# A change to a kernel

A Trainium2 kernel in raw Bass. Each change is traced through the code before it is run; then its result is given, and at the end why.

## The inputs

From the reference program:

~~~python
D_MODEL = 1024
BATCH = 1
SEQ = 256
DEPTH = 2
N_MIXERS = 2
N_DIFF = (DEPTH + 1) // 2
N_RET = DEPTH // 2
DA_HEADS = 8
DA_HEAD_DIM = 64
DA_V_DIM = 2 * DA_HEAD_DIM
Q_BLOCK = 128
RET_HEADS = 4
RET_DK = 256
RET_DV = 512
RET_CHUNK = 128
N_EXPERTS = 64
TOP_K = 8
N_GROUPS = 8
TOPK_GROUPS = 4
EXPERT_FF = 256
SHARED_FF = 256
ROUTED_SCALE = 2.5
DISPATCH_BLOCK = 128
EPS = 1e-6
kernel_name = "hybrid_diffattn_retnet_moe_adaln"
_drawn_inputs = setup_inputs
def setup_inputs(seed: int = 0) -> dict:
    key = jax.random.key(seed)
    ks = jax.random.split(key, 25)
    D, F, SF, E = D_MODEL, EXPERT_FF, SHARED_FF, N_EXPERTS
    nrm = lambda k, shape, s: jax.random.normal(k, shape, jnp.float32) * s
    gain = lambda k, shape: 1.0 + 0.02 * jax.random.normal(k, shape, jnp.float32)
    ret_in = 2 * RET_HEADS * RET_DK + 2 * RET_HEADS * RET_DV
    return {
        "x": nrm(ks[0], (BATCH, SEQ, D), 1.0),
        "c": nrm(ks[1], (BATCH, D), 1.0),
        "norm_mix": gain(ks[2], (DEPTH, D)),
        "norm_ffn": gain(ks[3], (DEPTH, D)),
        "ada_w": nrm(ks[4], (DEPTH, D, 6 * D), 0.5 * D ** -0.5),
        "ada_b": nrm(ks[5], (DEPTH, 6 * D), 0.02),
        "da_w_in": nrm(ks[6], (N_DIFF, D, 6 * DA_HEADS * DA_HEAD_DIM), D ** -0.5),
        "da_w_out": nrm(ks[7], (N_DIFF, DA_HEADS * DA_V_DIM, D), (DA_HEADS * DA_V_DIM) ** -0.5),
        "da_lq1": nrm(ks[8], (N_DIFF, DA_HEAD_DIM), 0.1),
        "da_lk1": nrm(ks[9], (N_DIFF, DA_HEAD_DIM), 0.1),
        "da_lq2": nrm(ks[10], (N_DIFF, DA_HEAD_DIM), 0.1),
        "da_lk2": nrm(ks[11], (N_DIFF, DA_HEAD_DIM), 0.1),
        "da_subln": gain(ks[12], (N_DIFF, DA_V_DIM)),
        "ret_w_in": nrm(ks[13], (N_RET, D, ret_in), D ** -0.5),
        "ret_w_out": nrm(ks[14], (N_RET, RET_HEADS * RET_DV, D), (RET_HEADS * RET_DV) ** -0.5),
        "ret_gn": gain(ks[15], (N_RET, RET_HEADS * RET_DV)),
        "router_w": nrm(ks[16], (DEPTH, D, E), D ** -0.5),
        "router_b": nrm(ks[17], (DEPTH, E), 0.01),
        "exp_w1": nrm(ks[18], (DEPTH, E, D, F), D ** -0.5),
        "exp_w3": nrm(ks[19], (DEPTH, E, D, F), D ** -0.5),
        "exp_w2": nrm(ks[20], (DEPTH, E, F, D), F ** -0.5),
        "sh_w1": nrm(ks[21], (DEPTH, D, SF), D ** -0.5),
        "sh_w3": nrm(ks[22], (DEPTH, D, SF), D ** -0.5),
        "sh_w2": nrm(ks[23], (DEPTH, SF, D), SF ** -0.5),
        "final_norm": gain(ks[24], (D,)),
    }
def setup_inputs(seed=0):
    import zlib
    import numpy as np
    out = dict(_drawn_inputs(seed))
    spreads = {}
    factors = {'da_lk1': 4.382, 'da_lq2': 4.776, 'ret_gn': 6.727, 'final_norm': 2.847}
    for name, (base, spread) in spreads.items():
        noise = np.random.default_rng([zlib.crc32(name.encode()), seed]).standard_normal(out[name].shape)
        drawn = base * np.exp(spread * noise) if base else spread * noise
        out[name] = __import__('jax').numpy.asarray(drawn.astype(out[name].dtype))
    for name, factor in factors.items():
        out[name] = (out[name] * factor).astype(out[name].dtype)
    return out
~~~

## The kernel

This version passes the check below. Parts that the changes do not touch are left out, as marked.

~~~python
import math
from contextlib import ExitStack
import concourse.bass as bass
from concourse import mybir
F32 = mybir.dt.float32
BF16 = mybir.dt.bfloat16
I32 = mybir.dt.int32
ALU = mybir.AluOpType
ACT = mybir.ActivationFunctionType
AX_X = mybir.AxisListType.X
P = 128
EPS = 1e-6
# ... lines 13 to 15 left out
DA_HEADS, DA_DH = 8, 64
RET_HEADS, RET_DK = 4, 256
# ... lines 18 to 28 stand in the diff
    order += [("expert", 0, i) for i in range(192)]
    order += [("mix_in", 1, i) for i in range(24)] + [("mix_out", 1, i) for i in range(8)]
# ... lines 31 to 34 left out
def trunk(nc, x, c, norm_mix, norm_ffn, ada_w, ada_b, da_w_in, da_w_out, da_lq1, da_lk1, da_lq2, da_lk2,
          da_subln, ret_w_in, ret_w_out, ret_gn, router_w, router_b, exp_w1, exp_w3, exp_w2,
          sh_w1, sh_w3, sh_w2, final_norm, out):
    _, T, D = x.shape
    TC, KD = T // P, D // P
    E = router_w.shape[2]
    PAIRS = E // 2
    NH = D // 512
    LAM_INIT = 0.8 - 0.6 * math.exp(-0.3 * 0)
    DEPTH = 2
    DA_ITEMS = 2 * DA_HEADS
    order, MOE0 = plan_stream()
# ... lines 47 to 49 left out
    with ExitStack() as ctx:
        def sb(name, shape, dt=F32):
            return ctx.enter_context(nc.sbuf_tensor(name, shape, dt))
        def sem(name):
            return ctx.enter_context(nc.semaphore(name))
        ring = sb("ring", [P, RING * TW])
        X = sb("X", [P, TC, D])
        HH = sb("HH", [P, 2 * TC * D])
        h = HH[:, 0:TC * D].rearrange("p (c d) -> p c d", c=TC)
        hT = HH[:, TC * D:].rearrange("p (k t) -> p k t", k=KD)
        mods = sb("mods", [P, 6, D])
        arena = sb("arena", [P, 12288])
# ... lines 62 to 68 left out
        before = sb("before", [P, GROUPS, GROUPS])
# ... lines 70 to 72 left out
        lsum = sb("lsum", [P, 2])
        lexp = sb("lexp", [P, 2])
        nlam = sb("nlam", [P, 1])
        subg = sb("subg", [P, 1])
        subs = sb("subs", [P, 1])
        gn = sb("gn", [P, 16])
        rw = sb("rw", [P, DEPTH, KD, E])
        rb = sb("rb", [P, DEPTH, E])
        soft = sb("soft", [P, 3, 2 * DA_HEADS, 2])
        decay = sb("decay", [P, RET_HEADS, T])
        ret_s = sb("ret_s", [P, T + P])
        ss = sb("ss", [P, 16])
# ... lines 85 to 100 stand in the diff
        ret_v = arena[:, 4096:8192].rearrange("p (c d) -> p c d", c=TC)
# ... lines 102 to 108 stand in the diff
        y = arena[:, 4096:5632].bitcast(BF16).rearrange("p (r d) -> p r d", r=3)
        S = arena[:, 5632:5760].bitcast(BF16)
# ... lines 111 to 137 left out
        npass = arena[0:1, 8692:8724].bitcast(I32)
# ... lines 139 to 150 stand in the diff
            sem(n) for n in ("sumsq", "meansq", "root", "h_ready", "h_turned", "hT_ready"))
        proj_done, proj_out = sem("proj_done"), sem("proj_out")
        scored, s_ready, exp_done, a_ready, a_turned, aT_ready, pv_done, o_ready = (
            sem(n) for n in ("scored", "s_ready", "exp_done", "a_ready", "a_turned", "aT_ready", "pv_done", "o_ready"))
        o_meansq, o_root, o_normed, o_turned, oT_ready = (
            sem(n) for n in ("o_meansq", "o_root", "o_normed", "o_turned", "oT_ready"))
        o_sumsq = sem("o_sumsq")
        lam_sums, lam_exp = sem("lam_sums"), sem("lam_exp")
        decay_arg, decay_exp, decay_ready = sem("decay_arg"), sem("decay_exp"), sem("decay_ready")
        out_done, x_new = sem("out_done"), sem("x_new")
        part_hi, rest_ready, part_mid, parts_ready = (sem(n) for n in ("part_hi", "rest_ready", "part_mid", "parts_ready"))
        logits_done, scores_ready, chosen_ready, ranks_done, route_ready = (
            sem(n) for n in ("logits_done", "scores_ready", "chosen_ready", "ranks_done", "route_ready"))
        sh_up, sh_silu, sh_ready, sh_down = (sem(n) for n in ("sh_up", "sh_silu", "sh_ready", "sh_down"))
        U = [{n: sem(f"{n}{l}") for n in (
# ... lines 166 to 195 left out
        def _(sp):
# ... lines 197 to 201 left out
            at = 0
            for l in range(DEPTH):
# ... lines 204 to 206 left out
                with sp.Fori(0, PAIRS // 2) as it:
                    for t in range(RING):
# ... lines 209 to 212 left out
                        if t % 3 < 2:
                            sp.dma_start(tile_in(n), w.rearrange("o (p k) n -> p (o k) n", k=KD)).then_inc(landed[n % RING], 16)
                        else:
                            sp.dma_start(tile_out(n), w.rearrange("o (p b) n -> p (o b) n", b=2)).then_inc(landed[n % RING], 16)
                at = MOE0[l] + 3 * E
        @block.gpsimd
        def _(pool):
            steps = [0]
            def step(ins):
# ... lines 222 to 229 stand in the diff
            step(nc.gpsimd.memset(upper[:, :], 1.0))
            step(nc.gpsimd.affine_select(out=upper[:, :], in_=upper[:, :], compare_op=ALU.is_gt, fill=0.0, base=0,
                                         pattern=[[1, P]], channel_multiplier=-1))
# ... lines 233 to 236 left out
            step(nc.gpsimd.affine_select(out=dist[:, :], in_=dist[:, :], compare_op=ALU.is_ge, fill=FAR, base=T - P,
                                         pattern=[[-1, T]], channel_multiplier=1))
# ... lines 239 to 242 left out
            step(nc.gpsimd.memset(before[:, :, :], 1.0))
# ... lines 244 to 270 stand in the diff
                u = U[l]
# ... lines 272 to 297 left out
        def _(act):
            act.dma_start(cT[:, :], c.rearrange("o (p k) -> p (o k)", k=KD)).then_inc(c_in, 16)
            act.dma_start(X[:, :, :], x[0].rearrange("(c p) d -> p c d", p=P)).then_inc(x_in, 16)
# ... lines 301 to 333 stand in the diff
                for tc in range(TC):
                    if n == 0:
                        act.wait_ge(x_in, 16)
                    nc.scalar.activation(h[:, tc, :], X[:, tc, :], ACT.Square, accum_out=ss[:, tc:tc + 1]
                                         ).then_inc(sumsq, 1)
                act.wait_ge(meansq, n + 1)
                nc.scalar.activation(rs[:, 0:TC], ss[:, 0:TC], ACT.Sqrt).then_inc(root, 1)
                norms[0] += 1
            def evict_hT():
                n = norms[0] - 1
                for m in range(4):
# ... lines 345 to 350 stand in the diff
                src = banks[3 + proj[0] % 4][:, :].rearrange("p (m t) -> p m t", m=2)
                if func is None:
                    nc.scalar.copy(dst, src).then_inc(proj_out, 1)
                else:
                    nc.scalar.activation(dst, src, func).then_inc(proj_out, 1)
                proj[0] += 1
                release(1)
# ... lines 358 to 361 left out
            def moe(l):
                norm_stats()
                evict_hT()
                nc.scalar.copy(parts[:, :, 0, :], h).then_inc(part_hi, 1)
                act.wait_ge(rest_ready, l + 1)
                nc.scalar.copy(parts[:, :, 1, :], h).then_inc(part_mid, 1)
# ... lines 368 to 379 left out
                with act.Fori(0, PAIRS) as q:
                    n = act.value_load(npass[0:1, bass.ds(q, 1)], min_val=1, max_val=4)
                    with act.Fori(0, n) as i:
                        g = act.snap(unit, min_val=0, max_val=127)
                        act.wait_ge(u["gathered"], g * 2 + 1)
                        nc.scalar.copy(xg[:, 0:4, :], banks[2][:, :].rearrange("p (k n) -> p k n", k=4)).then_inc(u["xg_lo"], 1)
# ... lines 386 to 388 left out
                        nc.scalar.copy(ehT, banks[2][:, 0:256].rearrange("p (b n) -> p b n", b=2)).then_inc(u["ehT_ready"], 1)
                        for hf in range(NH):
                            act.wait_ge(u[f"down{hf}"], g + 1)
                            nc.scalar.copy(y[:, 0, 512 * hf:512 * hf + 512], banks[hf][:, :]).then_inc(u["y_hi"], 1)
                        for hf in range(NH):
                            act.wait_ge(u[f"bank{hf}_read"], g + 2)
                            nc.scalar.copy(y[:, 1, 512 * hf:512 * hf + 512], y_rest[:, hf, :]).then_inc(u["y_mid"], 1)
                        act.reg_add(unit, unit, 1)
            def evict_aT(n):
                act.wait_ge(a_turned, n + 1)
# ... lines 399 to 418 stand in the diff
                                         bias=soft[:, 0, n, m:m + 1], accum_out=soft[:, 1, n, m:m + 1]).then_inc(exp_done, 1)
# ... lines 420 to 425 stand in the diff
                act.wait_ge(o_turned, m + 1)
                nc.scalar.activation(da_oT[:, 2 * m:2 * m + 2, :], banks[m][:, :].rearrange("p (k t) -> p k t", k=2),
                                     ACT.Copy, scale=subs[:, 0:1]).then_inc(oT_ready, 1)
# ... lines 429 to 443 left out
            for n in range(2 * RET_HEADS):
                hd, qb = n // 2, n % 2
                act.wait_ge(pv_done, DA_ITEMS + n + 1)
# ... lines 447 to 450 left out
                nc.scalar.copy(ret_o[:, qb, hd, :], banks[5 + n % 2][:, :]).then_inc(o_ready, 1)
# ... lines 452 to 460 left out
                act.dma_start(out[0, P * tc:P * (tc + 1), :], h[:, tc, :]).then_inc(written, 16)
# ... lines 462 to 476 stand in the diff
                for m in range(4):
# ... lines 478 to 484 left out
                pe.wait_ge(hT_ready, 4 * norms[0])
            proj = [0]
            def project(l, i, token_major):
                n = where["mix_in", l, i]
                arrived(pe, n)
                if proj[0] >= 4:
                    pe.wait_ge(proj_out, proj[0] - 3)
                bank, w = banks[3 + proj[0] % 4], tile_in(n)
                for m in range(2):
                    for k in range(KD):
                        tokens, columns = hT[:, k, P * m:P * m + P], w[:, k, P * m:P * m + P]
                        a, b = (tokens, w[:, k, :]) if token_major else (columns, hT[:, k, :])
                        ins = nc.tensor.matmul(bank[:, 256 * m:256 * m + 256], a, b, start=(k == 0), stop=(k == KD - 1))
                ins.then_inc(proj_done, 1)
                proj[0] += 1
            def mix_out(l, tiles, src):
                for i in range(tiles):
# ... lines 502 to 505 left out
                    for b in range(2):
                        for tc in range(TC):
                            for hf in range(NH):
                                ins = nc.tensor.matmul(banks[4 + NH * tc + hf][:, :], src[:, 2 * i + b, P * tc:P * tc + P],
                                                       w[:, b, 512 * hf:512 * hf + 512], start=(i == 0 and b == 0),
                                                       stop=(i == tiles - 1 and b == 1), skip_group_check=True)
# ... lines 512 to 517 stand in the diff
                                               start=(k == 0), stop=(k == KD - 1))
# ... lines 519 to 556 left out
                with pe.Fori(0, PAIRS // 2) as it:
                    for pair in range(2):
# ... lines 559 to 565 left out
                        with pe.Fori(0, n):
# ... lines 567 to 609 left out
                            for hf in range(NH):
# ... lines 611 to 617 left out
                                ins.then_inc(u["down0" if hf == 0 else "down1"], 1)
# ... lines 619 to 621 left out
                pe.wait_ge(u["y_ready"], total * 2 + 1)
# ... lines 623 to 638 stand in the diff
                    pe.wait_ge(s_ready, n - 1)
                for m in range(2):
                    ins = nc.tensor.matmul(banks[1 + 2 * (n % 2) + m][:, 0:P * (1 + qb)],
                                           qT[64 * m:64 * m + 64, hd, P * qb:P * qb + P],
                                           kT[64 * m:64 * m + 64, hd, 0:P * (1 + qb)], start=True, stop=True)
                ins.then_inc(scored, 1)
# ... lines 645 to 661 stand in the diff
            for n in range(DA_ITEMS):
                if n + 1 < DA_ITEMS:
                    scores(n + 1)
# ... lines 665 to 671 stand in the diff
                    for tc in range(TC):
                        ins = nc.tensor.transpose(banks[m][:, T * hh + P * tc:T * hh + P * tc + P], da_o[:, tc, 2 * m + hh, :], ident[:, :])
                ins.then_inc(o_turned, 1)
            pe.wait_ge(oT_ready, 4)
            mix_out(0, 4, da_oT)
            moe(0)
            turn_h()
            for i in range(24):
                project(1, i, token_major=(8 <= i < 16))
            pe.wait_ge(proj_out, 36)
            def ret_scores(hd):
                if hd >= 2:
                    pe.wait_ge(s_ready, DA_ITEMS + hd - 1)
                bank = banks[hd % 2]
# ... lines 686 to 691 left out
            def ret_attend(hd):
                pe.wait_ge(s_ready, DA_ITEMS + hd + 1)
                v = [ret_v[:, jb, 512 * hd:512 * hd + 512] for jb in range(2)]
                if hd >= 1:
                    pe.wait_ge(o_ready, DA_ITEMS + 2 * hd - 1)
# ... lines 697 to 718 left out
        def _(dve):
            steps = [0]
            def step(ins):
                ins.then_inc(dve_step, 1)
                steps[0] += 1
# ... lines 724 to 761 stand in the diff
                                                         in1=gain, op0=ALU.mult, op1=ALU.mult)
                    if n == 4:
                        ins.then_inc(h_ready, 1)
                if n < 4:
                    step(ins)
# ... lines 767 to 772 stand in the diff
                        ins = nc.vector.tensor_tensor(h[:, tc, 512 * hf:512 * hf + 512], banks[4 + NH * tc + hf][:, :],
                                                      mods[:, gate, 512 * hf:512 * hf + 512], ALU.mult)
                step(ins)
                nc.vector.tensor_tensor(X[:, :, :], X[:, :, :], h, ALU.add).then_inc(x_new, 1)
            def moe(l):
                dve.wait_ge(x_new, 1 + 2 * l)
                norm(3)
                dve.wait_ge(h_turned, 4 * norms[0])
                dve.wait_ge(part_hi, l + 1)
                nc.vector.tensor_tensor(h, h, parts[:, :, 0, :], ALU.subtract).then_inc(rest_ready, 1)
                dve.wait_ge(rest_ready, l + 1)
# ... lines 784 to 789 stand in the diff
                        ins = nc.vector.max(top[:, tc * GROUPS + gr, :], choice[:, tc, 8 * gr:8 * gr + 8])
# ... lines 791 to 848 left out
                with dve.Fori(0, PAIRS) as q:
                    n = dve.value_load(npass[0:1, bass.ds(q, 1)], min_val=1, max_val=4)
                    with dve.Fori(0, n):
# ... lines 852 to 862 left out
                        nc.vector.scalar_tensor_tensor(out=eh.rearrange("p b n -> p n b"),
                                                       in0=banks[1][:, 256:512].rearrange("p (n b) -> p n b", b=2),
                                                       scalar=w_slot, in1=sg[:, 0:256].rearrange("p (n b) -> p n b", b=2),
                                                       op0=ALU.mult, op1=ALU.mult).then_inc(u["eh_ready"], 1)
                        dve.wait_ge(u["combined"], g + 1)
                        nc.vector.tensor_copy(S, banks[3][:, 0:T]).then_inc(u["S_ready"], 1)
                        for hf in range(NH):
                            dve.wait_ge(u["y_hi"], g * 2 + hf + 1)
                            nc.vector.tensor_tensor(y_rest[:, hf, :], banks[hf][:, :], y[:, 0, 512 * hf:512 * hf + 512],
                                                    ALU.subtract).then_inc(u[f"bank{hf}_read"], 1)
                        for hf in range(NH):
                            dve.wait_ge(u["y_mid"], g * 2 + hf + 1)
                            nc.vector.tensor_tensor(y[:, 2, 512 * hf:512 * hf + 512], y_rest[:, hf, :],
                                                    y[:, 1, 512 * hf:512 * hf + 512], ALU.subtract).then_inc(u["y_ready"], 1)
                        dve.reg_add(unit, unit, 1)
# ... lines 878 to 885 stand in the diff
                step(nc.vector.reciprocal(soft[:, 2, n, :], soft[:, 1, n, :]))
                step(nc.vector.tensor_tensor(soft[:, 2, n, 1:2], soft[:, 2, n, 1:2], nlam[:, :], ALU.mult))
                if n >= 2:
                    dve.wait_ge(a_turned, n - 1)
                step(nc.vector.tensor_scalar(da_a[:, n % 2, 0:W], da_s[:, n % 2, 0, 0:W], soft[:, 2, n, 0:1], None, ALU.mult))
                nc.vector.scalar_tensor_tensor(out=da_a[:, n % 2, 0:W], in0=da_s[:, n % 2, 1, 0:W], scalar=soft[:, 2, n, 1:2],
# ... lines 892 to 900 stand in the diff
                slope = 2.0 ** (-8.0 * (hd + 1) / DA_HEADS)
# ... lines 902 to 905 left out
                for m in range(2):
                    ins = nc.vector.scalar_tensor_tensor(out=sn[:, m, :], in0=dist[:, T - W:T], scalar=-8.0 * slope,
                                                         in1=banks[1 + 2 * (n % 2) + m][:, 0:W], op0=ALU.mult, op1=ALU.add)
# ... lines 909 to 921 stand in the diff
            step(ins)
            step(nc.vector.tensor_reduce(ss[:, :], da_sq.rearrange("p c h d -> p (c h) d"), AX_X, ALU.add))
            nc.vector.tensor_scalar(ss[:, :], ss[:, :], 1.0 / P, EPS, ALU.mult, ALU.add).then_inc(o_meansq, 1)
            dve.wait_ge(o_root, 1)
            step(nc.vector.reciprocal(rs[:, :], rs[:, :]))
# ... lines 927 to 933 stand in the diff
            norm(0)
            dve.wait_ge(decay_ready, 1)
            for hd in range(RET_HEADS):
                dve.wait_ge(scored, DA_ITEMS + hd + 1)
                if hd >= 1:
                    dve.wait_ge(pv_done, DA_ITEMS + 2 * hd)
                nc.vector.scalar_tensor_tensor(out=ret_s[:, 0:T], in0=banks[hd % 2][:, 0:T], scalar=RET_DK ** -0.5,
                                               in1=decay[:, hd, :], op0=ALU.mult, op1=ALU.mult)
                nc.vector.scalar_tensor_tensor(out=ret_s[:, T:T + P], in0=banks[hd % 2][:, T:T + P], scalar=RET_DK ** -0.5,
                                               in1=decay[:, hd, 0:P], op0=ALU.mult, op1=ALU.mult).then_inc(s_ready, 1)
            dve.wait_ge(o_sumsq, 2 * RET_HEADS)
            nc.vector.tensor_scalar(ss[:, 0:8], ss[:, 0:8], 1.0 / 512, EPS, ALU.mult, ALU.add).then_inc(o_meansq, 1)
            dve.wait_ge(o_root, 2)
            step(nc.vector.reciprocal(rs[:, 0:8], rs[:, 0:8]))
            dve.wait_ge(o_ready, DA_ITEMS + 2 * RET_HEADS)
# ... lines 949 to 983 left out
~~~

## The check

Each version is built for the chip and then run in the instruction-level simulator with its race detector on. The run must end, and the outputs must be finite and agree with the reference within bounds. A version can fail by a data race, a semaphore race, a deadlock, NaN or inf, wrong values, a read of memory that it has not written, or a refusal by the build. The simulator fills memory that was never written with NaN and refuses most reads of bytes that still belong to an earlier tile.

## Change 1, to the kernel above

~~~diff
--- before.py
+++ after.py
@@ -18,11 +18,11 @@
 GROUPS, TOPG, TOPK = 8, 4, 8
 ROUTED_SCALE = 2.5
 FAR = 1e30
+LATER = [(0, 3), (0, 4), (0, 5)] + [(1, s) for s in range(6)]
+LATER_AT = [0, 1, 2, 4, 6, 9, 11, 13, 15]
 def plan_stream():
-    order = [("ada", 0, i) for i in range(24)]
-    for s in range(6):
-        order += [("mix_in", 0, 2 * s), ("mix_in", 0, 2 * s + 1)]
-        order += [("ada", 1, 4 * s + q) for q in range(4)]
+    order = [("ada", 0, i) for i in range(12)] + [("mix_in", 0, i) for i in range(12)]
+    order += [("ada", l, 4 * s + q) for l, s in LATER for q in range(4)]
     order += [("mix_out", 0, i) for i in range(4)]
     order += [("shared", 0, i) for i in range(3)] + [("pad",)] * 2
     moe = {0: len(order)}
@@ -85,16 +85,22 @@
         rs = sb("rs", [P, 16])
         banks = [ctx.enter_context(nc.psum_tensor(f"bank{i}", [P, 512], F32)) for i in range(8)]
         mod_dram = nc.dram_tensor("mod_dram", [DEPTH, 6, D], F32, kind="Internal").ap()
-        mrow = arena[:, 6144:7680].rearrange("p (s n) -> p s n", s=6)
-        brow = arena[:, 7680:9216].rearrange("p (s n) -> p s n", s=6)
-        nrow = arena[:, 9216:9728].rearrange("p (i n) -> p i n", i=2)
-        lvec = arena[:, 9728:9984].rearrange("p (i n) -> p i n", i=4)
-        lprod = arena[:, 9984:10112].rearrange("p (i n) -> p i n", i=2)
+        mrow0 = arena[:, 6144:6912].rearrange("p (s n) -> p s n", s=3)
+        brow0 = arena[:, 6912:7680].rearrange("p (s n) -> p s n", s=3)
+        nrow0 = arena[:, 7680:7936].rearrange("p (s n) -> p s n", s=1)
+        mrow = HH[:, 0:2304].rearrange("p (s n) -> p s n", s=9)
+        browA = HH[:, 2304:3072].rearrange("p (s n) -> p s n", s=3)
+        nrowA = HH[:, 3072:3328].rearrange("p (s n) -> p s n", s=1)
+        browB = arena[:, 8192:9728].rearrange("p (s n) -> p s n", s=6)
+        nrowB = arena[:, 9728:10240].rearrange("p (s n) -> p s n", s=2)
+        spread_q = arena[:, 0:512].rearrange("p (q m) -> p q m", q=4)
+        lvec = arena[:, 11264:11520].rearrange("p (i n) -> p i n", i=4)
+        lprod = arena[:, 11520:11648].rearrange("p (i n) -> p i n", i=2)
         qT = arena[:, 0:2048].rearrange("p (k t) -> p k t", k=8)
         kT = arena[:, 2048:4096].rearrange("p (k t) -> p k t", k=8)
         da_v = arena[:, 4096:6144].rearrange("p (c d) -> p c d", c=TC)
         da_o = arena[:, 6144:8192].rearrange("p (c h d) -> p c h d", c=TC, h=DA_HEADS)
-        da_oT = arena[:, 8192:10240].rearrange("p (h t) -> p h t", h=DA_HEADS)
+        da_oT = arena[:, 0:2048].rearrange("p (h t) -> p h t", h=DA_HEADS)
         da_s = arena[:, 10240:11264].rearrange("p (b m k) -> p b m k", b=2, m=2)
         da_a = arena[:, 11264:11776].rearrange("p (b k) -> p b k", b=2)
         da_aT = arena[:, 11776:12288].rearrange("p (b k q) -> p b k q", b=2, k=2)
@@ -102,7 +108,7 @@
         ret_sg = arena[:, 8192:12288].rearrange("p (c t) -> p c t", c=16)
         ret_yT = arena[:, 0:4096].rearrange("p (c t) -> p c t", c=16)
         ret_o = HH[:, :].rearrange("p (c h d) -> p c h d", c=TC, h=RET_HEADS)
-        da_sq = arena[:, 0:2048].rearrange("p (c h d) -> p c h d", c=TC, h=DA_HEADS)
+        da_sq = arena[:, 2048:4096].rearrange("p (c h d) -> p c h d", c=TC, h=DA_HEADS)
         ret_junk = cb.rearrange("p k m -> p (k m)").bitcast(BF16)
         parts = arena[:, 0:3072].bitcast(BF16).rearrange("p (c r d) -> p c r d", c=TC, r=3)
         xg = arena[:, 3072:4096].rearrange("p (k n) -> p k n", k=KD)
@@ -139,12 +145,14 @@
         rk = arena[:, 8724:8728]
         landed = [sem(f"landed{i}") for i in range(RING)]
         tiles_used = sem("tiles_used")
-        c_in, consts_in, x_in, rows_in = sem("c_in"), sem("consts_in"), sem("x_in"), [sem("rows_in0"), sem("rows_in1")]
+        c_in, consts_in, late_consts_in, x_in = sem("c_in"), sem("consts_in"), sem("late_consts_in"), sem("x_in")
+        rows0_in, rowsA_in, rowsB_in = sem("rows0_in"), sem("rowsA_in"), sem("rowsB_in")
         pool_consts, pool_step = sem("pool_consts"), sem("pool_step")
         rows_zero = sem("rows_zero")
         c_silu, cb_ready = sem("c_silu"), sem("cb_ready")
-        ada_done = [sem(f"ada_done{l}") for l in range(DEPTH)]
-        rows_ready = [sem(f"rows_ready{l}") for l in range(DEPTH)]
+        ada_done, bank_rows_read, rows_ready, row0_ready = (
+            sem(n) for n in ("ada_done", "bank_rows_read", "rows_ready", "row0_ready"))
+        spread_done, mods_dve, mods_act = sem("spread_done"), sem("mods_dve"), sem("mods_act")
         rows_stored = sem("rows_stored")
         mix_mods, moe_mods, last_gain = sem("mix_mods"), sem("moe_mods"), sem("last_gain")
         sumsq, meansq, root, h_ready, h_turned, hT_ready = (
@@ -222,8 +230,11 @@
                 ins.then_inc(pool_step, 1)
                 steps[0] += 1
                 pool.wait_ge(pool_step, steps[0])
-            nc.gpsimd.memset(brow[:, :, :], 0.0).then_inc(rows_zero, 1)
-            nc.gpsimd.memset(nrow[:, :, :], 0.0).then_inc(rows_zero, 1)
+            nc.gpsimd.memset(arena[:, 6912:7936], 0.0).then_inc(rows_zero, 1)
+            nc.gpsimd.memset(arena[:, 8192:10240], 0.0).then_inc(rows_zero, 1)
+            step(nc.gpsimd.memset(spread_q, 0.0))
+            step(nc.gpsimd.affine_select(out=spread_q, in_=spread_q, compare_op=ALU.not_equal, fill=1.0, base=0,
+                                         pattern=[[-32, 4], [0, P]], channel_multiplier=1))
             step(nc.gpsimd.memset(ident[:, :], 0.0))
             step(nc.gpsimd.affine_select(out=ident[:, :], in_=ident[:, :], compare_op=ALU.not_equal, fill=1.0, base=0,
                                          pattern=[[-1, P]], channel_multiplier=1))
@@ -244,27 +255,27 @@
             step(nc.gpsimd.affine_select(out=before[:, :, :], in_=before[:, :, :], compare_op=ALU.is_gt, fill=0.0, base=0,
                                          pattern=[[1, GROUPS], [-1, GROUPS]], channel_multiplier=0))
             nc.gpsimd.memset(ret_s[:, :], 0.0).then_inc(pool_consts, 1)
-            def store_rows(l):
-                pool.wait_ge(rows_ready[l], 1)
+            def store_rows(l, first, at, count):
+                pool.wait_ge(rows_ready, at + count)
                 for q in range(4):
-                    pool.dma_start(mod_dram[l].rearrange("s (q n) -> q s n", q=4)[q:q + 1],
-                                   mrow[32 * q:32 * q + 1, :, :]).then_inc(rows_stored, 16)
-                pool.wait_ge(rows_stored, 64 * (l + 1))
+                    pool.dma_start(mod_dram[l, first:first + count].rearrange("s (q n) -> q s n", q=4)[q:q + 1],
+                                   mrow[32 * q:32 * q + 1, at:at + count, :]).then_inc(rows_stored, 16)
             def spread(l, first, done):
                 for s in range(first, first + 3):
                     pool.dma_start(mods[:, s, :], mod_dram[l, s:s + 1, :].broadcast_to([P, D])).then_inc(done, 16)
             for hd in range(RET_HEADS):
                 nc.gpsimd.iota(decay[:, hd, :], pattern=[[1, T]], base=0, channel_multiplier=-1,
                                allow_small_or_imprecise_dtypes=True).then_inc(decay_arg, 1)
-            store_rows(0)
-            spread(0, 0, mix_mods)
-            spread(0, 3, moe_mods)
             pool.wait_ge(decay_exp, RET_HEADS)
             for hd in range(RET_HEADS):
                 ins = nc.gpsimd.affine_select(out=decay[:, hd, :], in_=decay[:, hd, :], compare_op=ALU.is_ge, fill=0.0,
                                               base=0, pattern=[[1, T]], channel_multiplier=-1)
             ins.then_inc(decay_ready, 1)
-            store_rows(1)
+            store_rows(0, 3, 0, 3)
+            pool.wait_ge(rows_stored, 64)
+            spread(0, 3, moe_mods)
+            store_rows(1, 0, 3, 6)
+            pool.wait_ge(rows_stored, 128)
             pool.wait_ge(x_new, 1)
             spread(1, 0, mix_mods)
             for l in range(DEPTH):
@@ -301,33 +312,15 @@
             for i, v in enumerate((da_lq1, da_lk1, da_lq2, da_lk2)):
                 act.dma_start(lvec[:, i, :], v.broadcast_to([P, DA_DH])).then_inc(consts_in, 16)
             act.dma_start(subg[:, :], da_subln.rearrange("a p -> p a"), allow_slow_non_contiguous=True).then_inc(consts_in, 16)
-            act.dma_start(gn[:, :], ret_gn.rearrange("a (c p) -> p (a c)", p=P), allow_slow_non_contiguous=True).then_inc(consts_in, 16)
-            for l in range(DEPTH):
-                act.dma_start(rw[:, l, :, :], router_w[l].rearrange("(p k) e -> p k e", k=KD)).then_inc(consts_in, 16)
-                act.dma_start(rb[:, l, :], router_b[l:l + 1, :].broadcast_to([P, E])).then_inc(consts_in, 16)
-            def load_rows(l):
-                for q in range(4):
-                    act.dma_start(brow[32 * q:32 * q + 1, :, :],
-                                  ada_b[l:l + 1].rearrange("a (s q n) -> q a s n", s=6, q=4)[q]).then_inc(rows_in[l], 16)
-                    for i, g in enumerate((norm_mix, norm_ffn)):
-                        act.dma_start(nrow[32 * q:32 * q + 1, i, :], g[l:l + 1, 256 * q:256 * (q + 1)]).then_inc(rows_in[l], 16)
-            act.wait_ge(rows_zero, 2)
-            load_rows(0)
+            act.wait_ge(rows_zero, 1)
+            for q in range(4):
+                act.dma_start(brow0[32 * q:32 * q + 1, :, :],
+                              ada_b[0:1].rearrange("a (s q n) -> q a s n", s=6, q=4)[q, :, 0:3]).then_inc(rows0_in, 16)
+                act.dma_start(nrow0[32 * q:32 * q + 1, 0, :], norm_mix[0:1, 256 * q:256 * (q + 1)]).then_inc(rows0_in, 16)
             act.wait_ge(c_in, 16)
             nc.scalar.activation(cs[:, :], cT[:, :], ACT.Silu).then_inc(c_silu, 1)
             def release(k):
                 act.sem_inc(tiles_used, k)
-            for s in range(6):
-                act.wait_ge(ada_done[0], s + 1)
-                release(4)
-            act.wait_ge(rows_ready[0], 1)
-            load_rows(1)
-            for hd in range(RET_HEADS):
-                log_g = math.log1p(-(2.0 ** (-5.0 - hd)))
-                act.wait_ge(decay_arg, hd + 1)
-                nc.scalar.activation(decay[:, hd, :], decay[:, hd, :], ACT.Exp, scale=log_g).then_inc(decay_exp, 1)
-            act.wait_ge(lam_sums, 1)
-            nc.scalar.activation(lexp[:, :], lsum[:, :], ACT.Exp).then_inc(lam_exp, 1)
             norms = [0]
             def norm_stats():
                 n = norms[0]
@@ -345,6 +338,30 @@
                     act.wait_ge(h_turned, 4 * n + m + 1)
                     nc.scalar.copy(hT[:, 2 * m:2 * m + 2, :], banks[m][:, :].rearrange("p (k t) -> p k t", k=2)
                                    ).then_inc(hT_ready, 1)
+            norm_stats()
+            for hd in range(RET_HEADS):
+                log_g = math.log1p(-(2.0 ** (-5.0 - hd)))
+                act.wait_ge(decay_arg, hd + 1)
+                nc.scalar.activation(decay[:, hd, :], decay[:, hd, :], ACT.Exp, scale=log_g).then_inc(decay_exp, 1)
+            act.wait_ge(lam_sums, 1)
+            nc.scalar.activation(lexp[:, :], lsum[:, :], ACT.Exp).then_inc(lam_exp, 1)
+            for s in range(3):
+                act.wait_ge(ada_done, s + 1)
+                release(4)
+            act.dma_start(gn[:, :], ret_gn.rearrange("a (c p) -> p (a c)", p=P), allow_slow_non_contiguous=True
+                          ).then_inc(late_consts_in, 16)
+            for l in range(DEPTH):
+                act.dma_start(rw[:, l, :, :], router_w[l].rearrange("(p k) e -> p k e", k=KD)).then_inc(late_consts_in, 16)
+                act.dma_start(rb[:, l, :], router_b[l:l + 1, :].broadcast_to([P, E])).then_inc(late_consts_in, 16)
+            act.wait_ge(rows_zero, 2)
+            for q in range(4):
+                act.dma_start(browB[32 * q:32 * q + 1, :, :],
+                              ada_b[1:2].rearrange("a (s q n) -> q a s n", s=6, q=4)[q]).then_inc(rowsB_in, 16)
+                for i, g in enumerate((norm_mix, norm_ffn)):
+                    act.dma_start(nrowB[32 * q:32 * q + 1, i, :], g[1:2, 256 * q:256 * (q + 1)]).then_inc(rowsB_in, 16)
+            for m, hf in ((1, 1), (0, 1), (2, 0), (2, 1)):
+                act.wait_ge(spread_done, {1: 1, 0: 2, 2: 3}[m])
+                nc.scalar.copy(mods[:, m, 512 * hf:512 * hf + 512], banks[2 + 2 * m + hf][:, :]).then_inc(mods_act, 1)
             proj = [0]
             def evict_proj(dst, func=None):
                 act.wait_ge(proj_done, proj[0] + 1)
@@ -399,20 +416,23 @@
                 W = P * (1 + n % 2)
                 nc.scalar.copy(da_aT[:, n % 2, 0:1 + n % 2, :], banks[5 + n % 2][:, 0:W].rearrange("p (b q) -> p b q", q=P)
                                ).then_inc(aT_ready, 1)
-            norm_stats()
             evict_hT()
-            for s in range(6):
-                for i in (2 * s, 2 * s + 1):
-                    if i < 4:
-                        evict_proj(qT[:, 2 * i:2 * i + 2, :])
-                    elif i < 8:
-                        evict_proj(kT[:, 2 * (i - 4):2 * (i - 4) + 2, :])
-                    else:
-                        evict_proj(da_v[:, :, 256 * (i - 8):256 * (i - 7)])
-                act.wait_ge(ada_done[1], s + 1)
-                release(4)
+            for i in range(12):
+                if i < 4:
+                    evict_proj(qT[:, 2 * i:2 * i + 2, :])
+                elif i < 8:
+                    evict_proj(kT[:, 2 * (i - 4):2 * (i - 4) + 2, :])
+                else:
+                    evict_proj(da_v[:, :, 256 * (i - 8):256 * (i - 7)])
+            for q in range(4):
+                act.dma_start(browA[32 * q:32 * q + 1, :, :],
+                              ada_b[0:1].rearrange("a (s q n) -> q a s n", s=6, q=4)[q, :, 3:6]).then_inc(rowsA_in, 16)
+                act.dma_start(nrowA[32 * q:32 * q + 1, 0, :], norm_ffn[0:1, 256 * q:256 * (q + 1)]).then_inc(rowsA_in, 16)
             for n in range(2 * DA_HEADS):
                 W = P * (1 + n % 2)
+                if n >= 2 and n - 2 in LATER_AT:
+                    act.wait_ge(ada_done, 3 + LATER_AT.index(n - 2) + 1)
+                    release(4)
                 act.wait_ge(s_ready, n + 1)
                 for m in range(2):
                     nc.scalar.activation(da_s[:, n % 2, m, 0:W], da_s[:, n % 2, m, 0:W], ACT.Exp, scale=0.125,
@@ -420,6 +440,10 @@
                 if n >= 1:
                     evict_aT(n - 1)
             evict_aT(2 * DA_HEADS - 1)
+            for k, at in enumerate(LATER_AT):
+                if at >= DA_ITEMS - 2:
+                    act.wait_ge(ada_done, 3 + k + 1)
+                    release(4)
             act.wait_ge(o_meansq, 1)
             nc.scalar.activation(rs[:, :], ss[:, :], ACT.Sqrt).then_inc(o_root, 1)
             for m in range(4):
@@ -462,15 +486,15 @@
             act.wait_ge(written, 16 * TC)
         @block.tensor
         def _(pe):
-            def ada(l, s):
+            def ada(l, s, bank):
                 tiles = [where["ada", l, 4 * s + q] for q in range(4)]
                 for n in tiles:
                     arrived(pe, n)
                 for k in range(KD):
                     for q in range(4):
-                        ins = nc.tensor.matmul(banks[s // 2][32 * q:32 * q + 32, 256 * (s % 2):256 * (s % 2) + 256],
+                        ins = nc.tensor.matmul(bank[32 * q:32 * q + 32, :],
                                                cb[:, k, :], tile_in(tiles[q])[:, k, :], start=(k == 0), stop=(k == KD - 1))
-                ins.then_inc(ada_done[l], 1)
+                ins.then_inc(ada_done, 1)
             norms = [0]
             def turn_h():
                 pe.wait_ge(h_ready, TC * (norms[0] + 1))
@@ -512,6 +536,7 @@
                     ins.then_inc(out_done, 1)
             def moe(l):
                 turn_h()
+                pe.wait_ge(late_consts_in, 16 * 5)
                 for tc in range(TC):
                     for k in range(KD):
                         ins = nc.tensor.matmul(banks[2][:, E * tc:E * tc + E], hT[:, k, P * tc:P * tc + P], rw[:, l, k, :],
@@ -623,16 +648,20 @@
                 combine(0, last=True)
                 combine(1, last=True).then_inc(routed_done, 1)
             pe.wait_ge(cb_ready, 1)
-            for s in range(6):
-                ada(0, s)
+            for s in range(3):
+                ada(0, s, banks[s // 2][:, 256 * (s % 2):256 * (s % 2) + 256])
             pe.wait_ge(pool_consts, 1)
+            for i, m in enumerate((1, 0, 2)):
+                pe.wait_ge(row0_ready, i + 1)
+                for q in range(4):
+                    ins = nc.tensor.matmul(banks[2 + 2 * m + q // 2][:, 256 * (q % 2):256 * (q % 2) + 256],
+                                           spread_q[:, q, :], mrow0[:, m, :], start=True, stop=True)
+                ins.then_inc(spread_done, 1)
+            pe.wait_ge(mods_act, 4)
             turn_h()
-            for s in range(6):
-                project(0, 2 * s, token_major=(s >= 4))
-                project(0, 2 * s + 1, token_major=(s >= 4))
-                ada(1, s)
+            for i in range(12):
+                project(0, i, token_major=(i >= 8))
             pe.wait_ge(proj_out, 12)
-            pe.wait_ge(rows_ready[1], 1)
             def scores(n):
                 hd, qb = n // 2, n % 2
                 if n >= 2:
@@ -645,17 +674,15 @@
             def turn_a(n):
                 pe.wait_ge(a_ready, n + 1)
                 if n >= 2:
-                    pe.wait_ge(aT_ready, n - 1)
+                    pe.wait_ge(o_ready, n - 1)
                 for kb in range(1 + n % 2):
                     ins = nc.tensor.transpose(banks[5 + n % 2][:, P * kb:P * kb + P], da_a[:, n % 2, P * kb:P * kb + P], ident[:, :])
                 ins.then_inc(a_turned, 1)
             def attend(n):
                 hd, qb = n // 2, n % 2
                 pe.wait_ge(aT_ready, n + 1)
-                if n >= 2:
-                    pe.wait_ge(o_ready, n - 1)
                 for kb in range(1 + qb):
-                    ins = nc.tensor.matmul(banks[7 * (n % 2)][:, 0:P], da_aT[:, n % 2, kb, :], da_v[:, kb, P * hd:P * hd + P],
+                    ins = nc.tensor.matmul(banks[5 + n % 2][:, T:T + P], da_aT[:, n % 2, kb, :], da_v[:, kb, P * hd:P * hd + P],
                                            start=(kb == 0), stop=(kb == qb))
                 ins.then_inc(pv_done, 1)
             scores(0)
@@ -665,7 +692,13 @@
                 turn_a(n)
                 if n >= 1:
                     attend(n - 1)
-            attend(DA_ITEMS - 1)
+                if n == DA_ITEMS - 1:
+                    attend(n)
+                if n in LATER_AT:
+                    k = LATER_AT.index(n)
+                    if k >= 2:
+                        pe.wait_ge(bank_rows_read, k - 1)
+                    ada(*LATER[k], banks[7 * (1 - k % 2)][:, 0:256])
             pe.wait_ge(o_normed, 1)
             for m in range(4):
                 for hh in range(2):
@@ -724,38 +757,28 @@
                 dve.wait_ge(dve_step, steps[0])
             dve.wait_ge(c_silu, 1)
             nc.vector.tensor_copy(cb[:, :, :], cs[:, :].unsqueeze(2).to_broadcast([P, KD, 32])).then_inc(cb_ready, 1)
-            dve.wait_ge(consts_in, 16 * 10)
+            dve.wait_ge(consts_in, 16 * 5)
             step(nc.vector.tensor_tensor(lprod, lvec[:, 0:4:2, :], lvec[:, 1:4:2, :], ALU.mult))
             nc.vector.tensor_reduce(lsum[:, :], lprod, AX_X, ALU.add).then_inc(lam_sums, 1)
             nc.vector.tensor_scalar(subs[:, :], subg[:, :], 1.0 - LAM_INIT, None, ALU.mult)
-            def mod_rows(l):
-                dve.wait_ge(rows_in[l], 16 * 12)
-                dve.wait_ge(ada_done[l], 6)
-                if l == 1:
-                    dve.wait_ge(rows_stored, 64)
-                for i in range(3):
-                    ins = nc.vector.tensor_tensor(mrow[:, 2 * i:2 * i + 2, :], banks[i][:, :].rearrange("p (s n) -> p s n", s=2),
-                                                  brow[:, 2 * i:2 * i + 2, :], ALU.add)
-                step(ins)
-                for i in range(2):
-                    ins = nc.vector.scalar_tensor_tensor(out=mrow[:, 1 + 3 * i, :], in0=mrow[:, 1 + 3 * i, :], scalar=1.0,
-                                                         in1=nrow[:, i, :], op0=ALU.add, op1=ALU.mult)
-                ins.then_inc(rows_ready[l], 1)
-            mod_rows(0)
-            dve.wait_ge(lam_exp, 1)
-            step(nc.vector.tensor_tensor(nlam[:, :], lexp[:, 1:2], lexp[:, 0:1], ALU.subtract))
-            step(nc.vector.tensor_scalar(nlam[:, :], nlam[:, :], -LAM_INIT, None, ALU.add))
             norms = [0]
-            def norm(first):
+            def norm_root():
                 n = norms[0]
                 dve.wait_ge(sumsq, TC * (n + 1))
                 nc.vector.tensor_scalar(ss[:, 0:TC], ss[:, 0:TC], 1.0 / D, EPS, ALU.mult, ALU.add).then_inc(meansq, 1)
                 dve.wait_ge(root, n + 1)
                 step(nc.vector.reciprocal(rs[:, 0:TC], rs[:, 0:TC]))
-                if n == 4:
+            def norm_apply(first):
+                n = norms[0]
+                if n == 0:
+                    dve.wait_ge(mods_dve, 2)
+                    dve.wait_ge(mods_act, 2)
+                elif n == 4:
                     dve.wait_ge(last_gain, 16)
+                elif first == 0:
+                    dve.wait_ge(mix_mods, 48)
                 else:
-                    dve.wait_ge(mix_mods if first == 0 else moe_mods, 48 * (n // 2 + 1))
+                    dve.wait_ge(moe_mods, 48 * (n // 2 + 1))
                 gain = mods[:, 0 if n == 4 else first + 1, :]
                 for tc in range(TC):
                     ins = nc.vector.scalar_tensor_tensor(out=h[:, tc, :], in0=X[:, tc, :], scalar=rs[:, tc:tc + 1],
@@ -767,6 +790,9 @@
                     for tc in range(TC):
                         nc.vector.tensor_tensor(h[:, tc, :], h[:, tc, :], mods[:, first, :], ALU.add).then_inc(h_ready, 1)
                 norms[0] += 1
+            def norm(first):
+                norm_root()
+                norm_apply(first)
             def update_x(gate):
                 for tc in range(TC):
                     for hf in range(NH):
@@ -784,6 +810,7 @@
                 dve.wait_ge(part_mid, l + 1)
                 nc.vector.tensor_tensor(parts[:, :, 2, :], h, parts[:, :, 1, :], ALU.subtract).then_inc(parts_ready, 1)
                 dve.wait_ge(scores_ready, l + 1)
+                dve.wait_ge(late_consts_in, 16 * 5)
                 step(nc.vector.tensor_tensor(choice, score, rb[:, l:l + 1, :].to_broadcast([P, TC, E]), ALU.add))
                 for tc in range(TC):
                     for gr in range(GROUPS):
@@ -878,8 +905,38 @@
                     dve.sem_inc(tiles_used, 6)
                 dve.wait_ge(routed_done, l + 1)
                 update_x(5)
-            norm(0)
-            mod_rows(1)
+            norm_root()
+            dve.wait_ge(lam_exp, 1)
+            step(nc.vector.tensor_tensor(nlam[:, :], lexp[:, 1:2], lexp[:, 0:1], ALU.subtract))
+            step(nc.vector.tensor_scalar(nlam[:, :], nlam[:, :], -LAM_INIT, None, ALU.add))
+            dve.wait_ge(rows0_in, 16 * 8)
+            dve.wait_ge(ada_done, 3)
+            step(nc.vector.tensor_tensor(mrow0[:, 1, :], banks[0][:, 256:512], brow0[:, 1, :], ALU.add))
+            nc.vector.scalar_tensor_tensor(out=mrow0[:, 1, :], in0=mrow0[:, 1, :], scalar=1.0, in1=nrow0[:, 0, :],
+                                           op0=ALU.add, op1=ALU.mult).then_inc(row0_ready, 1)
+            nc.vector.tensor_tensor(mrow0[:, 0, :], banks[0][:, 0:256], brow0[:, 0, :], ALU.add).then_inc(row0_ready, 1)
+            nc.vector.tensor_tensor(mrow0[:, 2, :], banks[1][:, 0:256], brow0[:, 2, :], ALU.add).then_inc(row0_ready, 1)
+            for i, m in enumerate((1, 0)):
+                dve.wait_ge(spread_done, i + 1)
+                nc.vector.tensor_copy(mods[:, m, 0:512], banks[2 + 2 * m][:, :]).then_inc(mods_dve, 1)
+            norm_apply(0)
+            def later_rows(k):
+                l, sec = LATER[k]
+                if k == 0:
+                    dve.wait_ge(rowsA_in, 16 * 8)
+                if k == 3:
+                    dve.wait_ge(rowsB_in, 16 * 12)
+                bias = browA[:, k, :] if l == 0 else browB[:, sec, :]
+                dve.wait_ge(ada_done, 3 + k + 1)
+                ins = nc.vector.tensor_tensor(mrow[:, k, :], banks[7 * (1 - k % 2)][:, 0:256], bias, ALU.add)
+                ins.then_inc(bank_rows_read, 1)
+                dve.wait_ge(bank_rows_read, k + 1)
+                if sec % 3 == 1:
+                    gain = nrowA[:, 0, :] if l == 0 else nrowB[:, sec // 3, :]
+                    nc.vector.scalar_tensor_tensor(out=mrow[:, k, :], in0=mrow[:, k, :], scalar=1.0, in1=gain,
+                                                   op0=ALU.add, op1=ALU.mult).then_inc(rows_ready, 1)
+                else:
+                    dve.sem_inc(rows_ready, 1)
             def finish_a(n):
                 W = P * (1 + n % 2)
                 dve.wait_ge(exp_done, 2 * n + 2)
@@ -892,9 +949,7 @@
                                                in1=da_a[:, n % 2, 0:W], op0=ALU.mult, op1=ALU.add).then_inc(a_ready, 1)
             def keep_o(n):
                 dve.wait_ge(pv_done, n + 1)
-                if n == 0:
-                    dve.wait_ge(rows_stored, 128)
-                nc.vector.tensor_copy(da_o[:, n % 2, n // 2, :], banks[7 * (n % 2)][:, 0:P]).then_inc(o_ready, 1)
+                nc.vector.tensor_copy(da_o[:, n % 2, n // 2, :], banks[5 + n % 2][:, T:T + P]).then_inc(o_ready, 1)
             for n in range(DA_ITEMS):
                 hd, qb = n // 2, n % 2
                 W = P * (1 + qb)
@@ -909,13 +964,18 @@
                 step(ins)
                 step(nc.vector.tensor_reduce(soft[:, 0, n, :], sn, AX_X, ALU.max))
                 nc.vector.tensor_scalar(soft[:, 0, n, :], soft[:, 0, n, :], -0.125, None, ALU.mult).then_inc(s_ready, 1)
+                if n >= 3:
+                    keep_o(n - 3)
                 if n >= 1:
                     finish_a(n - 1)
-                if n >= 3:
-                    keep_o(n - 3)
+                if n >= 2 and n - 2 in LATER_AT:
+                    later_rows(LATER_AT.index(n - 2))
             finish_a(DA_ITEMS - 1)
             for n in range(DA_ITEMS - 3, DA_ITEMS):
                 keep_o(n)
+            for k, at in enumerate(LATER_AT[:-1]):
+                if at >= DA_ITEMS - 2:
+                    later_rows(k)
             dve.wait_ge(o_ready, DA_ITEMS)
             for tc in range(TC):
                 ins = nc.vector.tensor_tensor(da_sq[:, tc], da_o[:, tc], da_o[:, tc], ALU.mult)
@@ -927,7 +987,9 @@
             o2 = da_o.rearrange("p c h d -> p (c h) d")
             nc.vector.tensor_tensor(o2, o2, rs[:, :].unsqueeze(2).to_broadcast([P, 2 * DA_HEADS, P]), ALU.mult
                                     ).then_inc(o_normed, 1)
+            later_rows(len(LATER) - 1)
             dve.wait_ge(out_done, 4)
+            dve.wait_ge(rows_stored, 128)
             update_x(2)
             moe(0)
             dve.wait_ge(x_new, 2)
~~~

### Trace

**Step 1. The hunks in order.**
- `plan_stream`: layer 0 `ada` 12 tiles, `mix_in` 12, then 36 `ada` tiles following `LATER`/`LATER_AT`.
- Buffers: `mrow0`, `brow0`, `nrow0`, `browB`, `nrowB`, `spread_q`, `lvec`, `lprod` in `arena`; `mrow`, `browA`, `nrowA` in `HH`; `da_oT` to 0:2048, `da_sq` to 2048:4096.
- Semaphores: `late_consts_in`, `rows0_in`, `rowsA_in`, `rowsB_in`, `bank_rows_read`, `row0_ready`, `spread_done`, `mods_dve`, `mods_act`; `ada_done` and `rows_ready` become single.
- Pool: zeroing, `spread_q`, new `store_rows` calls, decay work earlier.
- ACT: constants split, `norm_stats` earlier, mods copies from banks 3, 5, 6, 7, releases inside attention.
- PE: `ada` takes a bank; spreading matmuls in banks 2 to 7; attend moves to banks 5/6 columns 256:384; later `ada` in banks 7/0.
- DVE: `norm` split, row 0 work, `later_rows`, `keep_o` before `finish_a`, wait on `rows_stored` before `update_x(2)`.

**Step 2. Stream and tile counts.** Old prefix: 24 + 6·(2+4) + 4 + 3 + 2 = 69. New: 12 + 12 + 36 + 4 + 3 + 2 = 69. PE consumes 12 `ada`, 12 projections, then k = 0..8 in `LATER` order, as planned. ACT releases 3·4, 12·1, 9·4. For k = 7, at = 13, the release is at n = 15; k = 8, at = 15, is released after the loop by `if at >= DA_ITEMS - 2`. `RING` is left out; the loop `for t in range(RING)` over `PAIRS // 2` with three tiles per expert points to 12. Tiles of k then need the release of k − 3: k = 3 (PE item 4) needs k = 0, released at ACT item 2; k = 8 needs k = 5, released at item 11. No cycle there.

**Step 3. Constants.** Four `lvec` loads plus `subg` make 5, matching `wait_ge(consts_in, 16 * 5)`. `gn` plus 2·2 make 5, matching `late_consts_in`. `rows0_in`: 4·2 = 8. `rowsA_in`: 8. `rowsB_in`: 4·3 = 12. All counts agree. PE waits before reading `rw`, DVE before `rb`.

**Step 4. The spreading matmul.** The select value is p − 32q; `not_equal` keeps 0 and fills 1 at p = 32q, giving `out[m', n] = mrow0[32q, n]`. Could an unread row be NaN? `memset(arena[:, 6912:7936])` covers `brow0` and `nrow0`, and `ada` writes all four 32-row strips, so every row is finite. `pool_consts` follows the stepped writes of `spread_q`. `qT` overlays `spread_q`, but ACT writes it after `spread_done` 3.

**Step 5. Banks around the spread.** m = 1 uses banks 4,5; m = 0 uses 2,3; m = 2 uses 6,7. Values 1, 2, 3 of `row0_ready` and `spread_done` follow (1, 0, 2) on all engines. DVE reads 4 and 2, ACT 5, 3, 6, 7. Before `turn_h` PE waits for `mods_act` 4 and `h_ready`, which follows the DVE copies. `norm_apply` waits for `mods_act` 2, meaning halves (1,1) and (0,1). Gate row 2 reaches DVE through PE's `mods_act` 4 and later `out_done`. Closed.

**Step 6. HH overlays.** `browA` occupies 2304:3072, inside `hT`. ACT issues its load after `proj_done` 12, so PE has finished reading. Its rows outside 32q are not zeroed, but they hold finite `hT` values and are never stored. `mrow` lies over `h` and the first 256 columns of `hT`; the first write is at DVE item 2, after `scored`, which follows all projections. `update_x(2)` overwrites `h` only after `rows_stored` 128 = 8 stores of 16.

**Step 7. Arena overlays.** `da_oT` over `qT`: ACT writes it after `o_turned`, past all scores. `da_sq` over `kT`: DVE writes after `o_ready` 16. `browB` and `nrowB` are zeroed by the second memset, and `rows_zero` 2 is awaited. `da_o` overlays `mrow0`, whose PE reads precede attention.

**Step 8. Attention banks.** `turn_a(n)` writes bank 5 + n%2 after `o_ready` n − 1, meaning `keep_o(n-2)`; that read follows `attend(n-2)`, which followed `aT_ready` n − 1. The removed aT wait is thus implied. `attend(n)` waits for `aT_ready` n + 1, so ACT has left the bank. Is there a cycle? n = 3: `turn_a(3)` needs `keep_o(1)` and `finish_a(3)`, both at DVE item 4 in that order. n = 15: it needs `keep_o(13)`, in the tail after `finish_a(15)`, and `pv_done` 14 comes from PE item 14. Closed.

**Step 9. Later rows, first to middle.** k = 0 in bank 7, k = 1 in bank 0, k = 2 in bank 7 after `bank_rows_read` 1. That increment is at DVE item 2, needing only `ada` of PE item 0. k = 5 at item 9 needs `later_rows(3)` at item 6. `rows_ready` reaches 3 after layer 0 and 9 at the end. `sem_inc` comes after a wait on the row's own increment, so each store sees finished rows.

**Step 10. Last row.** k = 8 gives `banks[7 * (1 - 8 % 2)]`, bank 7, written in PE item 15. DVE reads it in `later_rows(len(LATER) - 1)`, placed after the `o_normed` instruction. What does PE do once `o_normed` arrives? It transposes into banks 0 to 3, waits for `oT_ready` 4, then `mix_out(0, 4, da_oT)` writes `banks[4 + NH * tc + hf]`. With NH = 2, tc = 1, hf = 1 that is bank 7.

**Step 11. Does anything order that read before the write?** `o_normed` is incremented by the instruction before the read. `oT_ready` comes from ACT, which waits on `o_turned` from PE; neither depends on the late DVE read. PE's largest wait on `bank_rows_read` is k − 1 = 7 for k = 8, while this read gives 9. Its other increment, `rows_ready` 9, goes only to Pool. The tiles of `mix_out` depend on ACT's releases. Lines 502 to 505 are left out and unchanged, so they cannot name the new semaphore; nor does DVE signal PE between this read and its wait `out_done` 4. The chain is open.

**Step 12. Same partitions and bytes?** The read covers bank 7 columns 0:256 on all partitions; the matmul writes columns 0:512 of the same bank. The Trainium skill's PSUM page says two engines in one bank and quadrant must be kept apart by semaphores and that the hardware does not arbitrate. The DVE read is probably early in time, since PE has transposes and ACT evictions first, but timing is no ordering. Bank 0 (k = 7) is different: its read at DVE item 15 precedes `o_normed`.

**Step 13. Weighing.** Counts, overlays and wait cycles close. One pair stays unordered: DVE's last `later_rows` read of bank 7 against PE's first `mix_out` write there. If timing keeps them apart, the values would be right, but a detector that follows the semaphores should report the pair. The forecast is a data race in PSUM bank 7.

Verdict before the run: it fails with a data race (chance of passing: 10 in 100).

### Result

The version failed with a data race.

~~~text
PsumBankConflict: PSUM bank conflict (core 0): PE WRITE(bank7) and the earlier DVE READ(bank7) both use PSUM bank 7, partitions 0-31, and nothing orders them: the earlier instruction is DVE instruction #180 and engine PE is only synchronized with DVE instructions through #179.
Prior Instruction I-3878 : DVE TensorTensor wait:S[ada_done]>=12 out=[dt.float32@HH_set+2048:[[4096, 128], [1, 256]]] in=[dt.float32@bank7_set:[[512, 128], [1, 256]], dt.float32@arena_set+9472:[[12288, 128], [1, 256]]] op=AluOpType.add  update:S[bank_rows_read]++1
Current Instruction I-1987 :  PE Matmult out=[dt.float32@bank7_set:[[512, 128], [1, 512]]] in=[dt.float32@ring_set+512:[[24576, 128], [1, 512]], dt.float32@arena_set+128:[[12288, 128], [1, 128]]] start_tensor_calc=True stop_tensor_calc=False tile_size=(128, 128) tile_position=(0, 0) 
~~~

## Trying a fix

Step 11 found it: instruction #180 (I-3878), with `ada_done` 12 and `HH_set+2048`, is k = 8, and I-1987 is the 512-column `mix_out` write. PE must wait for `bank_rows_read` 9. Waiting before `mix_out` keeps the late read's place.

~~~diff
--- before.py
+++ after.py
@@ -707,4 +707,5 @@
                 ins.then_inc(o_turned, 1)
             pe.wait_ge(oT_ready, 4)
+            pe.wait_ge(bank_rows_read, len(LATER))
             mix_out(0, 4, da_oT)
             moe(0)
~~~

`len(LATER)` is 9, and only the last `later_rows` brings `bank_rows_read` to 9, so its read of bank 7 precedes every `mix_out` write. No cycle arises: that read needs `ada_done` 12, which PE gives in item 15, and `rowsB_in`, whose loads ACT issues before attention. Bank 0 was already read before `o_normed`. The remaining risk is a second fault in the many overlays, hidden until now because the run stopped here. Chance of passing: 86 in 100.

The patched version passed the check.

The run confirms that the program ends with values within bounds and no reported race in the simulator; it was not run on a chip. The patch cures the fault. PE's wait for all 9 row reads stands before the first `mix_out` matmul, so the writes to banks 4 to 6 wait too, although only the bank 7 write needs it. That gives up a possible overlap of those writes with the late read.

## Why change 1 failed

The rule is in the message and in the Trainium skill's PSUM page: accesses by two engines to one bank and quadrant need a semaphore order, since the hardware does not arbitrate. Before change 1 the last DVE read of bank 7 ahead of `mix_out` was `keep_o`, which preceded `o_normed`, and the row reads used banks 0 to 2, ordered by `pe.wait_ge(rows_ready[1], 1)`.

On a chip the hazard is the same. Overlap there would give an error and probably wrong data; transposes and evictions make it unlikely (not run).

The trace in hindsight. The forecast was right, by the right cause; steps 10 and 11 decided it.

Step 9 is false in "needing only `ada` of PE item 0": `later_rows(0)` also waits for `rowsA_in` at 16 * 8. ACT issues those loads before its attention loop, so no cycle follows.

Step 2 infers that `RING` is 12; the message's ring row of 24576 elements, at 8 * 256 = 2048 per tile, agrees. Step 11 touches left-out lines 502 to 505; the message, with PE synchronized only through DVE #179, settles that they supply no order. The pass of the patched version supports the closed doubts on counts, overlays and cycles, in the simulator only.

To carry over. When a consumer's last PSUM read is moved behind the instruction whose semaphore the producer waits on, check that the producer's next write to the same bank and quadrant is ordered after that read completes, directly or through other engines, especially when an earlier blanket wait was removed.
